# A change to a kernel

A Trainium2 kernel in raw Bass. Each change is traced through the code before it is run; then its result is given, and at the end why.

## The inputs

From the reference program:

~~~python
D_MODEL = 1024
BATCH = 1
SEQ = 1024
DEPTH = 2
DEC_BATCH = 8
DEC_SEQ = 8
PAST_LEN = 8192
PAGE_SIZE = 128
N_EVEN = (DEPTH + 1) // 2
N_ODD = DEPTH // 2
HEAD_DIM = 64
SB_HEADS = 8
SB_WIDTH = SB_HEADS * HEAD_DIM
SB_BLOCK = 128
SSM_WIDTH = D_MODEL // 2
SSM_GROUP = 16
SSM_GROUPS = SSM_WIDTH // SSM_GROUP
SSM_STATE = 64
DIL_PATTERNS = ((128, 1), (512, 4), (2048, 16))
DIL_HEADS = 4
DIL_WIDTH = DIL_HEADS * HEAD_DIM
DIL_BLOCK = 128
ML_HEADS = 4
ML_HEAD_DIM = 128
ML_WIDTH = ML_HEADS * ML_HEAD_DIM
ML_CHUNK = 64
D_FF = 4 * D_MODEL
ROPE_THETA = 10000.0
LN_EPS = 1e-5
DN_ALPHA = (2 * DEPTH) ** 0.25
DN_BETA = (8 * DEPTH) ** -0.25
EVEN_IN = 3 * SB_WIDTH + SSM_WIDTH
EVEN_OUT = SB_WIDTH + SSM_WIDTH
ODD_IN = 3 * len(DIL_PATTERNS) * DIL_WIDTH + 4 * ML_WIDTH + 2 * ML_HEADS
ODD_OUT = DIL_WIDTH + ML_WIDTH
kernel_name = "hybrid_sb_s5_dilated_mlstm_step"
~~~

The reference program's inputs, by name, type and shape:

~~~text
x_prompt: float32 [1, 1024, 1024]
x_sample: float32 [8, 8, 1024]
cache_sb_kv: float32 [1, 640, 128, 2, 8, 64]
state_ssm: float32 [1, 8, 2, 32, 64]
cache_dil0_kv: float32 [1, 8, 128, 2, 4, 64]
cache_dil1_kv: float32 [1, 8, 512, 2, 4, 64]
cache_dil2_kv: float32 [1, 8, 2048, 2, 4, 64]
state_mlstm_c: float32 [1, 8, 4, 128, 128]
state_mlstm_n: float32 [1, 8, 4, 128]
state_mlstm_m: float32 [1, 8, 4]
page_table: int32 [8, 64]
w_in_even: float32 [1, 1024, 2048]
w_out_even: float32 [1, 1024, 1024]
sb_bias: float32 [1, 8]
ssm_lambda_re: float32 [1, 32, 64]
ssm_lambda_im: float32 [1, 32, 64]
ssm_log_dt: float32 [1, 32]
ssm_b_re: float32 [1, 32, 64, 16]
ssm_b_im: float32 [1, 32, 64, 16]
ssm_c_re: float32 [1, 32, 16, 64]
ssm_c_im: float32 [1, 32, 16, 64]
ssm_d: float32 [1, 32, 16]
ssm_w_glu: float32 [1, 512, 512]
w_in_odd: float32 [1, 1024, 4360]
w_out_odd: float32 [1, 768, 1024]
mlstm_b_if: float32 [1, 2, 4]
ln_mix_g: float32 [2, 1024]
ln_mix_b: float32 [2, 1024]
ln_ffn_g: float32 [2, 1024]
ln_ffn_b: float32 [2, 1024]
ffn_w1: float32 [2, 1024, 4096]
ffn_w2: float32 [2, 4096, 1024]
~~~

## The kernel

This version passes the check below. Parts that the changes do not touch are left out, as marked.

~~~python
from contextlib import ExitStack
import numpy as np
import concourse.bass as bass
import concourse.mybir as mybir
F32 = mybir.dt.float32
I32 = mybir.dt.int32
F32R = mybir.dt.float32r
ALU = mybir.AluOpType
ACT = mybir.ActivationFunctionType
AX = mybir.AxisListType
P = 128
SEQ = 1024
DB, DS = 8, 8
NSMP = DB * DS
NT = SEQ + NSMP
D = 1024
KD = D // P
TT = 9
# ... lines 19 to 29 left out
def next_left(nc):
    return (nc._sbuf_addr_for_side("left") + 31) // 32 * 32
class Kernel:
    def __init__(self, nc, io, ctx):
        self.nc, self.io, self.ctx = nc, io, ctx
        self.ident = ctx.enter_context(nc.sbuf_tensor("ident", [P, P], F32))
        self.eps = ctx.enter_context(nc.sbuf_tensor("eps", [P, 1], F32))
        self.sems, self.late = [], []
        self.x = self.xT = None
        self.x_given = [io["x_prompt"][0, t * P:(t + 1) * P, :] for t in range(TT - 1)] + [io["x_sample"].rearrange("b s d -> (b s) d")]
# ... lines 40 to 46 left out
        return self.nc.alloc_sbuf_tensor_at(name, [P, KD, NT], F32R, offset=self.xT_at)
    def sem(self, name):
        self.sems.append(self.nc.alloc_semaphore(name))
        return self.sems[-1]
    def late_sem(self, name, value):
        sem = self.nc.alloc_semaphore(name)
# ... lines 53 to 56 left out
        self.sems = []
        self.nc.all_engine_barrier()
class HighWeights:
    def __init__(self, raw_at, first, second):
        self.raw_at, self.pieces = raw_at, (first, second)
# ... lines 62 to 65 left out
    def __init__(self, K, name, shape, source, side="right", at=None):
        self.K, self.source, self.ctx = K, source, ExitStack()
        if at is None:
            self.w = self.ctx.enter_context(K.nc.sbuf_tensor(name, shape, F32, side=side))
        else:
            self.w = K.nc.alloc_sbuf_tensor_at(name, shape, F32, offset=at)
        self.ready = K.nc.alloc_semaphore(name + "_ld")
    def start(self, sp):
        w = self.w[:, :, :] if len(self.w.shape) == 3 else self.w[:, :].rearrange("p (k n) -> p k n", n=self.source.shape[-1])
        sp.dma_start(w, self.source).then_inc(self.ready, 16)
# ... lines 76 to 79 left out
def load_exp_and_ln(nc):
    nc.scalar.add_instruction(mybir.InstLoadActFuncSet(name=nc.get_next_instruction_name(), act_func_set_id=EXP_AND_LN,
                                                       engine=mybir.EngineType.Activation, ins=[], outs=[]))
class Chain:
    def __init__(self, eng, sem, base=0):
        self.eng, self.sem, self.n, self.base = eng, sem, 0, base
    def __call__(self, ins):
        self.n += 1
        ins.then_inc(self.sem, 1)
        self.eng.wait_ge(self.sem, self.base + self.n)
# ... lines 90 to 93 left out
def turn_and_project(K, T, xH, xL, qT_at, uT_at):
    nc, io = K.nc, K.io
    w_in = io["w_in_even"][0].rearrange("(k p) n -> p k n", p=P)
    RING, PIECES, NB = 4, 4, 6
    PK = KD // PIECES
    with ExitStack() as ctx:
        sb = lambda name, shape, dt=F32: ctx.enter_context(nc.sbuf_tensor("pe_" + name, shape, dt))
        at = lambda name, offset, dt: nc.alloc_sbuf_tensor_at("pe_" + name, [P, KD, HALF], dt, offset=offset)
# ... lines 102 to 108 left out
        banks = [ctx.enter_context(nc.psum_tensor(f"pe_b{i}", [P, 512], F32)) for i in range(NB)]
# ... lines 110 to 278 left out
def stick_prompt(K, T, I, space):
    nc, io = K.nc, K.io
    NB = SEQ // P
# ... lines 282 to 285 left out
        sb = lambda name, shape: ctx.enter_context(nc.sbuf_tensor("sp_" + name, shape, F32))
# ... lines 287 to 292 left out
        loaded, cleared, logits, left, read, summed, weights, turned, out_done, out_copied, kept = (
            K.sem("sp_" + n) for n in ("ld", "clr", "lg", "left", "read", "sum", "w", "trn", "od", "oc", "kept"))
# ... lines 295 to 453 left out
    def __init__(self, K, ctx):
        self.K = K
        sb = lambda name, shape, dt=F32: ctx.enter_context(K.nc.sbuf_tensor("si_" + name, shape, dt, side="right"))
        self.table = sb("table", [1, DB * NPAGES], I32)
        self.bias, self.mask = sb("bias", [P, 1]), sb("mask", [P, 2, 4, NSMP])
        self.hmask, self.sel = sb("hmask", [P, 2, P]), sb("sel", [P, 4, 2 * DS])
        self.table_loaded, self.loaded, self.cleared = K.sem("si_tab"), K.sem("si_ld"), K.sem("si_clr")
        self.kv_loaded = [[K.sem(f"si_kv{i}_{b}") for b in range(2)] for i in range(SLOTS)]
        self.cache = K.io["cache_sb_kv"][0].rearrange("n (p r) c h d -> n p r (c h d)", r=2)
        self.kv = []
# ... lines 464 to 467 left out
        io = self.K.io
        sp.dma_start(self.table[:, :], io["page_table"].rearrange("b n -> (b n)").rearrange("(a n) -> a n", a=1)).then_inc(self.table_loaded, 16)
        for c, b, at, src in row_blocks():
# ... lines 471 to 475 left out
        for c, b, at, src in row_blocks():
# ... lines 477 to 493 left out
    nc, io = K.nc, K.io
    with ExitStack() as ctx:
        sb = lambda name, shape, dt=F32: ctx.enter_context(nc.sbuf_tensor("ss_" + name, shape, dt))
        more = sb("kv", [P, LOOSE, 4, 2 * HW])
        I.kv += [more[:, i] for i in range(LOOSE)]
        kv, kv_loaded, bias, mask, hmask, sel = I.kv, I.kv_loaded, I.bias, I.mask, I.hmask, I.sel
        kT = sb("kT", [P, 2, 4, 2, 2, PAIRS, 2])
        z, l, left = sb("z", [P, 2, 2 * PAGE]), sb("l", [P, 3, 2 * PAGE + 1]), sb("left", [P, 3, 2 * PAGE + 1])
# ... lines 502 to 506 left out
        pair = om[:, 0, :]
# ... lines 508 to 511 left out
        S = {n: K.sem("ss_" + n) for n in (
            "set", "qbd", "zn", "dve", "wn", "wnt", "wntc", "pvn", "newacc", "k_turned", "logits",
            "share", "kept", "summed", "weights", "w_turned", "wT_ready", "pv_done", "om", "sel", "out", "znc", "nkept", "nsh")}
# ... lines 515 to 735 left out
SG, SC, SS = 32, 16, 64
SJ = SG * SS // P
# ... lines 738 to 744 left out
LC = DS
# ... lines 746 to 749 left out
class SpaceInputs:
    def __init__(self, K, ctx):
        self.K = K
        sb = lambda name, shape: ctx.enter_context(K.nc.sbuf_tensor("s5i_" + name, shape, F32, side="right"))
        self.lam, self.ldt, self.ssm_d = sb("lam", [P, 2, SJ]), sb("ldt", [P, SJ]), sb("d", [P, 4])
        self.bn = sb("bn", [P, 2, SJ, SC])
        self.loaded = K.nc.alloc_semaphore("s5i_ld")
    LOADS = 7
    def load(self, sp):
        io, ld = self.K.io, self.loaded
        flat = lambda n: io[n][0].rearrange("g p -> (g p)").rearrange("(j p) -> p j", p=P)
        with self.K.nc.allow_non_contiguous_dma(reason="small"):
# ... lines 762 to 770 left out
    def __init__(self, K, I, ctx):
        self.K, self.I = K, I
        sb = lambda name, shape: ctx.enter_context(K.nc.sbuf_tensor("s5f_" + name, shape, F32))
        self.cf, self.pw = sb("cf", [P, 24, SJ]), sb("pw", [P, 2, LC + 1, SJ])
        self.bb, self.tmpb = sb("bb", [P, 2, SJ, SC]), sb("tmpb", [P, SJ, SC])
        self.E = K.xT[:, 4:8, :].rearrange("p a b -> p (a b)")[:, 0:2 * SJ * NCH].rearrange("p (r j k) -> p r j k", r=2, j=SJ)
        self.m8 = self.cf[:, 3, :]
        self.dt_set, self.lrdt_set, self.mag_set, self.red_set, self.trig_set, self.own = (
            K.sem("s5f_" + n) for n in ("dt", "lrdt", "mag", "red", "trig", "own"))
# ... lines 780 to 783 left out
        (dt, lrdt, mag, m8, den, rden, am1, t0, t1, t2, gr, gi, th, n_, red, ab, sn, cs_) = self.parts()
# ... lines 785 to 789 left out
        a.activation(m8, lrdt, ACT.Exp, scale=float(LC)).then_inc(self.mag_set, 1)
# ... lines 791 to 796 left out
        (dt, lrdt, mag, m8, den, rden, am1, t0, t1, t2, gr, gi, th, n_, red, ab, sn, cs_) = self.parts()
        lr, li, own = self.I.lam[:, 0, :], self.I.lam[:, 1, :], self.own
# ... lines 799 to 891 left out
    nc, io = K.nc, K.io
# ... lines 893 to 895 left out
        sb = lambda name, shape, dt=F32: ctx.enter_context(nc.sbuf_tensor("s5_" + name, shape, dt))
# ... lines 897 to 910 left out
        outs = work[0:2 * DB, 0, 0:SJ * P].rearrange("p (j s) -> p j s", j=SJ)
# ... lines 912 to 914 left out
        W = LC * SJ * SC
# ... lines 916 to 918 left out
        G = [g.rearrange("p (r n) -> p r n", r=2) for g in (work[:, 0, 0:2 * QUARTER * NCH],
                                                            cpad[:, :, :, :].rearrange("p r j c -> p (r j c)"))]
        banks = [ctx.enter_context(nc.psum_tensor(f"s5_b{i}", [P, 512], F32)) for i in range(8)]
        xb, kb, tb = banks[0:4], banks[4:6], banks[6:8]
        y_set = [banks[4:7], banks[0:3]]
        S = {n: K.sem("s5_" + n) for n in ("h0ld", "cld", "padz", "kz", "caz", "own", "wr", "wi",
                                           "cturn", "cS", "hturn", "h0", "wturn", "bT", "kd", "KT", "xd", "xc", "cat", "ca",
                                           "tapped", "rin", "pin", "scan", "pback", "Hset", "Hn", "yd", "yc", "lastr", "fin", "fturn", "osem", "sto")}
# ... lines 927 to 1081 left out
                    v.sem_inc(S["fin"], 1)
# ... lines 1083 to 1189 left out
    nc, io = K.nc, K.io
# ... lines 1191 to 1193 left out
        sb = lambda name, shape: ctx.enter_context(nc.sbuf_tensor("gp_" + name, shape, F32))
        wg, sq, y = T["wg"], sb("sq", [P, 4, NT]), sb("y", [P, 4, NT])
        banks = [ctx.enter_context(nc.psum_tensor(f"gp_b{i}", [P, 512], F32)) for i in range(8)]
        cubic, sig, gelu, done, gates, fin = (K.sem("gp_" + n) for n in ("cub", "sig", "gelu", "done", "gate", "fin"))
# ... lines 1198 to 1252 left out
def project_and_norm(K, tag, weights, kt, residual, gain, bias, high_part, low, ahead, given=None, high_w=None):
    nc, io = K.nc, K.io
    LAG = 2
    with ExitStack() as ctx:
        sb = lambda name, shape: ctx.enter_context(nc.sbuf_tensor(f"{tag}_{name}", shape, F32))
# ... lines 1258 to 1268 left out
        centred, scaled, normed, turned, high, split = (K.sem(f"{tag}_{n}") for n in ("cen", "scl", "nrm", "trn", "high", "low"))
# ... lines 1270 to 1453 left out
def feed_forward(K, tag, layer, xH, xL, first_w1, gain, bias, rows, ahead=None):
    nc, io = K.nc, K.io
    w1d = io["ffn_w1"][layer].rearrange("(k p) n -> p k n", p=P)
    w2d = io["ffn_w2"][layer].rearrange("(c f p) n -> c p f n", f=FC // P, p=P)
    UP, DOWN = KF * 3, 2 * TT
    flat = lambda ap: ap.rearrange("p a b -> p (a b)")
    HSLOTS = 3
    with ExitStack() as ctx:
        sb = lambda name, shape, dt=F32: ctx.enter_context(nc.sbuf_tensor(f"{tag}_{name}", shape, dt))
# ... lines 1463 to 1477 left out
        dn_b = [ctx.enter_context(nc.psum_tensor(f"{tag}_d{i}", [P, 512], F32)) for i in range(4)]
# ... lines 1479 to 1784 left out
WINDOWS = ((128, 1), (512, 4), (2048, 16))
DILH = 4
DW = DILH * HD
# ... lines 1788 to 1794 left out
    r, at = t * P // (SEQ // step), t * P % (SEQ // step)
    return slice(at * step + r, (at + P - 1) * step + r + 1, step)
def dilated_project(K, G, g, weights, ahead):
    nc, io = K.nc, K.io
# ... lines 1799 to 1802 left out
    with ExitStack() as ctx:
        sb = lambda name, shape: ctx.enter_context(nc.sbuf_tensor(tag + name, shape, F32))
# ... lines 1805 to 1812 left out
        v_b = [ctx.enter_context(nc.psum_tensor(f"{tag}ps_v{i}", [P, 512], F32)) for i in range(2)]
# ... lines 1814 to 1950 left out
def dilated_both(K, G, g, weights, ahead):
# ... lines 1952 to 1959 left out
    with ExitStack() as ctx:
        sb = lambda name, shape: ctx.enter_context(nc.sbuf_tensor(tag + name, shape, F32))
        ps = lambda name, shape: ctx.enter_context(nc.psum_tensor(f"{tag}ps_{name}", shape, F32))
# ... lines 1963 to 1997 left out
        with nc.Block() as block:
# ... lines 1999 to 2095 left out
            def _(v):
# ... lines 2097 to 2119 left out
                def scale(u):
# ... lines 2121 to 2231 left out
def last_prompt_and_rows(K, G, weights, next_weights, first_keys):
# ... lines 2233 to 2235 left out
    NTL, ZN = SEQ // P, 3
# ... lines 2237 to 2239 left out
    Mrow, cols, wold = G["Mrow"], G["cols"], G["wold"]
    with ExitStack() as ctx:
        sb = lambda name, shape: ctx.enter_context(nc.sbuf_tensor(tag + name, shape, F32))
        ps = lambda name, shape: ctx.enter_context(nc.psum_tensor(f"{tag}ps_{name}", shape, F32))
        z, pT = sb("z", [P, ZN, DILH, 2 * P]), sb("pT", [P, 2, DILH, 2 * P])
        mask = sb("mask", [P, 2 * P])
# ... lines 2246 to 2248 left out
        banks = [ps(f"r{i}", [P, 512]) for i in range(4)]
        mask_ld, logits, z_ready, m_ready, exps, probs, lse_ready, w_turned, pT_ready, out_done, o_copied, l_turned, l_copied, own, lg = (
# ... lines 2251 to 2256 left out
        wif, bif, selh = row("wif", [P, KD, 32 + MH]), row("bif", [MH, 2]), row("selh", [MH, MH, P])
        reset, x, l, B, g_, d0 = (row(n, [MH, NT]) for n in ("reset", "x", "l", "B", "g", "d0"))
        gs, before, end_m, ends, one, m_out, wo = (row(n, [MH, NSMP]) for n in ("gs", "bf", "em", "ends", "one", "mo", "wo"))
        R = row("R", [P, NT])
        ld, pe_s, dv, ac, st, zeroed = (K.sem("mr_" + n) for n in ("ld", "pe", "dv", "ac", "st", "zero"))
# ... lines 2262 to 2268 stand in the diff
            @block.sync
            def _(sp):
                sp.dma_start(mask[:, :], io["c_bandmask"][1]).then_inc(mask_ld, 16)
# ... lines 2272 to 2288 left out
            def _(pe):
# ... lines 2290 to 2321 left out
                def gates():
                    pe.wait_ge(ld, 96)
                    for n, (n0, nn) in enumerate(N_SLICES):
                        for k in range(KD):
                            mm = pe.matmul(banks[n][0:32 + MH, 0:nn], wif[:, k, :], K.xT[:, k, n0:n0 + nn],
                                           start=(k == 0), stop=(k == KD - 1))
                        mm.then_inc(pe_s, 1)
# ... lines 2329 to 2338 stand in the diff
                    pe.wait_ge(keys_kept, KEYS)
                    for t in range(TT):
                        r = rows_of(t)
                        pe.transpose(banks[t // 4][0:r, (t % 4) * P:(t % 4 + 1) * P], R[:, t * P:t * P + r], K.ident[:, :])
# ... lines 2343 to 2361 left out
            def _(v):
# ... lines 2363 to 2375 left out
                def scale(u):
# ... lines 2377 to 2502 left out
def dilated_combine(K, tag, oT, lse, cT, slices, beside=None):
    nc, io = K.nc, K.io
    ntok = cT.shape[2]
    with ExitStack() as ctx:
# ... lines 2507 to 2514 left out
        if beside:
            mkT, first_keys, w_keys, w_next = beside
            key_b = [ctx.enter_context(nc.psum_tensor(f"{tag}k{i}", [P, 512], F32)) for i in range(2)]
            keys_done, keys_kept, moved = (K.sem(tag + n) for n in ("kd", "kk", "mv"))
        with nc.Block() as block:
# ... lines 2520 to 2589 left out
            def _(pe):
# ... lines 2591 to 2600 left out
                for i, (pair, n0, nn) in enumerate(units):
                    if i >= 2:
                        pe.wait_ge(us, i - 1)
                    for g in range(3):
                        rows = slice(32 * g, 32 * g + DILH)
# ... lines 2606 to 2610 left out
MH, MD = 4, 128
# ... lines 2612 to 2616 left out
def mlstm_project(K, G, first_slab):
    nc, io = K.nc, K.io
    w_in = io["w_in_odd"][0].rearrange("(k p) n -> p k n", p=P)
    mqT, mkT, kn, ve, og = G["mqT"], G["mkT"], G["kn"], G["ve"], G["og"]
# ... lines 2621 to 2638 left out
    NB = 4
    groups = range(3)
    NK = P + NSMP
    NKV = 3 * DB
    per_class = [min(WINDOWS[g][1], DS) for g in groups]
    rows = [io[f"cache_dil{g}_kv"][0].rearrange("b (n r) s h d -> b n r s (h d)", r=WINDOWS[g][1]) for g in groups]
    scratch = [nc.dram_tensor(f"mp_q{g}", (NSMP, DW), F32, kind="Internal").ap() for g in groups]
    scores_at, turn_at, new_at, collect_at = [14, 23, 34], [18, 27, 42], [19, 28, 43], [23, 34, 53]
    value_units = [19, 20, 21, 22, 28, 30, 31, 33, 43, 46, 49, 52]
    SETS = 3
    with ExitStack() as ctx:
        sb = lambda name, shape: ctx.enter_context(nc.sbuf_tensor("mp_" + name, shape, F32))
        slab = [first_slab.w, sb("w1", [P, KD, MSLAB])]
        w_loaded = [first_slab.ready, K.sem("mp_w1l")]
        banks = [ctx.enter_context(nc.psum_tensor(f"mp_b{i}", [P, 512], F32)) for i in range(NB)]
# ... lines 2654 to 2660 stand in the diff
        s_ = sb("s", [P, 2, DB, DS, DILH])
        mask, z = sb("mask", [NSMP, 3, NK]), sb("z", [NSMP, DILH, NK])
        pn, on = sb("pn", [NSMP, DILH, NSMP]), sb("on", [P, 2, NSMP])
        free = 2 * DS * DW * 4
# ... lines 2665 to 2667 left out
        pT = [[pT0[:, 0:4], pT0[:, 4:8]], [pT1[0][:, :, :, :], pT1[1][:, :, :, :]], [pT2[:, 0:4], pT2[:, 4:8]]]
# ... lines 2669 to 2675 left out
        n_b = [s_bank[1 + i][0:NSMP, 0:2 * NSMP].rearrange("p (a k) -> p a k", a=2) for i in range(2)]
# ... lines 2677 to 2680 left out
        q_out, mask_ld, mult, red, pv = (K.sem("mp_" + n) for n in ("qo", "mk", "mu", "red", "pv"))
        k_ld, q_ld = ([K.sem(f"mp_{n}{i}") for i in range(SETS)] for n in ("kl", "ql"))
        v_ld = [K.sem(f"mp_vl{i}") for i in range(2)]
        raw, centred, exps, scaled, logs, lse_set, turned, l_turned, probs, lse_out, new_out, new_kept, fin, dv = (
            K.sem("mp_" + n) for n in ("raw", "cen", "exp", "scl", "log", "lse", "trn", "ltr", "prb", "lo", "no", "nk", "fin", "dv"))
        cleared, rows_ld, zeroed, masked, gathered = (K.sem("mp_" + n) for n in ("clr", "rld", "zero", "msk", "gat"))
        with nc.Block() as block:
            @block.sync
            def _(sp):
# ... lines 2690 to 2707 left out
                for j in range(4):
                    at = slice(QUAD * j, QUAD * (j + 1))
                    sp.dma_start(hm[at, :], io["c_hmask"][0:QUAD, 0:DW]).then_inc(rows_ld, 16)
# ... lines 2711 to 2716 stand in the diff
                p.wait_ge(ones, 1)
                for half in range(2):
                    p.memset(pT[1][half].rearrange("p b c r -> p (b c r)"), 0.0).then_inc(zeroed, 1)
# ... lines 2720 to 2902 left out
            def _(v):
# ... lines 2904 to 2923 left out
                def scale(g):
# ... lines 2925 to 2944 left out
                for w in range(4):
                    for b in range(DB):
# ... lines 2947 to 2953 left out
                        if w >= 1 and b == 3:
                            scale(w - 1)
                        if w >= 1 and b == 4:
                            log_sum(w - 1)
                        if n < NKV:
# ... lines 2959 to 2979 stand in the diff
        cs, ns, sns = (nc.alloc_sbuf_tensor_at(name, shape, F32, offset=kept_at + 4 * at) for name, shape, at in (
            ("mc_cs", [P, MH, P], 0), ("mc_ns", [MH, P], MH * P), ("ms_ns", [DB * MH, P], (MH + 1) * P)))
        rows = lambda name, shape: ctx.enter_context(nc.sbuf_tensor("ms_" + name, shape, F32))
# ... lines 2983 to 3006 stand in the diff
        with nc.Block() as block:
# ... lines 3008 to 3016 stand in the diff
                    sp.dma_start(craw[:, h % 2], io["state_mlstm_c"][0, :, h].rearrange("b v k -> v b k")).then_inc(cl[h % 2], 16)
# ... lines 3018 to 3033 stand in the diff
                running(4)
                running(5)
# ... lines 3036 to 3048 left out
            def _(pe):
                def scores(u):
                    c, h = units[u]
                    t = slice(c * P, (c + 1) * P)
                    if u >= 1:
                        pe.wait_ge(pr, u)
                    pe.matmul(s_b[:, 0, :], mkT[:, h, t], mqT[:, h, t], start=True, stop=True).then_inc(sc, 1)
# ... lines 3056 to 3074 stand in the diff
                        pe.wait_ge(hc, u)
                    pe.transpose(h_b[:, :], hg[:, u % 2, :], K.ident[:, :]).then_inc(ht, 1)
                def sample_scores(h):
# ... lines 3078 to 3083 left out
                    pe.matmul(ss_b[:, 0, :], mkT[:, h, SEQ:NT], mqT[:, h, SEQ:NT], start=True, stop=True)
                    pe.matmul(ss_b[:, 1, :], selh[:, h, 0:NSMP], Mrow[:, SEQ:NT], start=True, stop=True).then_inc(s_sc, 1)
                def state_in(h, q):
                    if q == 1:
                        pe.wait_ge(cin, 3 * h + 1)
                    else:
                        pe.wait_ge(cl[h % 2], 16 * (h // 2 + 1))
                        if h >= 1:
                            pe.wait_ge(co, 2 * h)
                    for b in range(4):
                        mm = pe.transpose(t_b[:, b, :], craw[:, h % 2, 4 * q + b, :], K.ident[:, :])
                    mm.then_inc(tin, 1)
                def sample_values(h):
                    pe.wait_ge(cin, 3 * h + 3)
                    pe.wait_ge(pre, h + 1)
                    pe.wait_ge(s_pr, h + 1)
                    for b in range(DB):
                        pe.matmul(sv_b[:, 1, :], qm[:, b, :], sCT[:, h % 2, b, :], start=(b == 0), stop=(b == DB - 1))
                    pe.matmul(sv_b[:, 0, :], spT[:, :], ve[0:NSMP, L, h, :], start=True, stop=True).then_inc(s_nd, 1)
# ... lines 3103 to 3108 stand in the diff
                    if i == 2:
                        pe.wait_ge(ur, 3 * h + 1)
                    for b in range(b0, b1):
                        mm = pe.matmul(su_b[i % 2][:, b - b0, :], kwm[:, b, :], ve[0:NSMP, L, h, :], start=True, stop=True)
# ... lines 3113 to 3116 left out
                def state_out(h, q):
                    if q == 1:
                        pe.wait_ge(co, 2 * h + 1)
                    else:
                        pe.wait_ge(ur, 3 * h + 3)
# ... lines 3122 to 3132 stand in the diff
                        new_states(sample_at(s, 8), 2)
                    if sample_at(s, 0) is not None:
                        sample_scores(sample_at(s, 0))
# ... lines 3136 to 3157 left out
            def _(p):
                def add_mask(c):
                    p.wait_ge(m_ld[c % RING], 16 * (c // RING + 1))
                    p.tensor_tensor(Mall[:, c % RING], Mall[:, c % RING], mask[:, :].unsqueeze(1).to_broadcast([P, MH, P]), ALU.add).then_inc(masked, 1)
# ... lines 3162 to 3167 left out
                def place_keys(h):
                    if h >= 1:
                        p.wait_ge(pd, 3 * h)
                    p.tensor_tensor(wsm[:, :], bmask[:, :], cols[0:NSMP, L, 3, h:h + 1].to_broadcast([NSMP, DB]), ALU.mult).then_inc(wsr, 1)
                    p.wait_ge(wsr, h + 1)
                    p.tensor_tensor(kwm[:, :, :], kn[0:NSMP, L, h * MD:(h + 1) * MD].unsqueeze(1).to_broadcast([NSMP, DB, P]),
                                    wsm[:, :].unsqueeze(2).to_broadcast([NSMP, DB, P]), ALU.mult).then_inc(kr, 1)
# ... lines 3175 to 3182 stand in the diff
                    c, h = units[u]
                    if h == 1 and 2 <= c + 1 < NCK:
                        add_mask(c + 1)
# ... lines 3186 to 3192 left out
            def _(v):
                step = Chain(v, dv)
                v.memset(CT[:, :, :].rearrange("p a b -> p (a b)"), 0.0).then_inc(c0, 1)
                def weights(u):
                    v.wait_ge(ex, u + 1)
                    v.wait_ge(sc, u + 1)
                    if u >= 2:
                        v.wait_ge(nd, u - 1)
                    v.scalar_tensor_tensor(pT[:, u % 2, :], s_b[:, 0, :], MD ** -0.5, e[:, u % 2, :], ALU.mult, ALU.mult).then_inc(pr, 1)
                def outputs(u):
                    c, h = units[u]
# ... lines 3204 to 3214 stand in the diff
                    step(v.reciprocal(f, d))
                    if u >= 2:
                        v.wait_ge(ht, u - 1)
                    v.scalar_tensor_tensor(hg[:, u % 2, :], n[:, 0:MD], f, og[:, c, h * MD:(h + 1) * MD], ALU.mult, ALU.mult).then_inc(hr, 1)
# ... lines 3219 to 3242 left out
                def add_states(h, i):
                    b0, b1 = GROUPS[i]
                    v.wait_ge(pd, 3 * h + i + 1)
                    v.tensor_tensor(sCT[:, h % 2, b0:b1, :], sCT[:, h % 2, b0:b1, :], su_b[i % 2][:, 0:b1 - b0, :], ALU.add).then_inc(ur, 1)
# ... lines 3247 to 3257 stand in the diff
                        keep_sums(sample_at(s, 8))
                    if sample_at(s, 1) is not None:
# ... lines 3260 to 3273 left out
            def _(a):
# ... lines 3275 to 3285 left out
                def keep_sample(h):
                    a.wait_ge(s_ht, h + 1)
                    a.activation(K.xT[:, 2 + h, SEQ:NT], sh_b[:, 0:NSMP], ACT.Copy).then_inc(s_hc, 1)
                def state_out(h, q):
                    if h >= 2 and q == 0:
# ... lines 3291 to 3297 stand in the diff
                        if s >= 2:
                            a.wait_ge(pr, s - 1)
                        a.activation(e[:, s % 2, :], Mall[:, c % RING, h, :], ACT.Exp, bias=cols[:, c, 0, h:h + 1], scale=-1.0).then_inc(ex, 1)
# ... lines 3301 to 3307 stand in the diff
                    if sample_at(s, 8) is not None:
                        keep_sample(sample_at(s, 8))
# ... lines 3310 to 3316 left out
                    if 1 <= s <= NU:
                        u = s - 1
                        c, h = units[u]
# ... lines 3320 to 3326 stand in the diff
                        a.wait_ge(ht, u + 1)
                        a.activation(K.xT[:, 2 + h, c * P:(c + 1) * P], h_b[:, :], ACT.Copy).then_inc(hc, 1)
                a.wait_ge(nin, 2)
                a.activation(sns[:, :], nTo_b, ACT.Copy).then_inc(s_sto, 1)
def program(nc, io):
    with ExitStack() as ctx:
        K = Kernel(nc, io, ctx)
        with ExitStack() as even:
# ... lines 3335 to 3367 left out
            with nc.sbuf_tensor("po0_wh1", [P, 4, D], F32R) as second:
# ... lines 3369 to 3384 left out
        kept, kept_at = ctx.enter_context(ExitStack()), next_left(nc)
        G["Mrow"], G["cols"], G["wold"] = (kept.enter_context(nc.sbuf_tensor(n, shape, F32)) for n, shape in (
            ("Mrow", [MH, NT]), ("cols", [P, TT, 4, MH]), ("wold", [P, MH, NE])))
        G["Mrow_kept"] = nc.dram_tensor("Mrow_kept", (MH, SEQ), F32, kind="Internal").ap()
        with ExitStack() as dil:
# ... lines 3390 to 3400 left out
            outs, sums, rest = G["oT_at"], G["lseT_at"], w2_at + 4 * KD * 2 * DW
# ... lines 3402 to 3411 left out
            right = nc._sbuf_addr_for_side("right")
            G["cT"] = odd.enter_context(nc.sbuf_tensor("cT", [P, 2, NT], F32, side="right"))
# ... lines 3414 to 3426 left out
        with ExitStack() as ml:
# ... lines 3428 to 3431 left out
            G["og_at"] = next_left(nc)
            G["og"] = sb("og", [P, TT, MW])
            mlstm_project(K, G, last_keys)
# ... lines 3435 to 3444 stand in the diff
        high, low = K.high_xT("xH1"), layer.enter_context(nc.sbuf_tensor("xL1", [P, KD, NT], F32R))
        w1 = first_w1(K, 1)
        with ExitStack() as split:
            high_w = HighWeights(po1_at, *(split.enter_context(nc.sbuf_tensor(f"po1_wh{i}", [P, 3, D], F32R)) for i in range(2)))
# ... lines 3449 to 3452 left out
        outs = [io["y_prompt"][0, t * P:(t + 1) * P, :] for t in range(TT - 1)] + [io["y_sample"].rearrange("b s d -> (b s) d")]
        feed_forward(K, "f1", 1, high[:, :, :], low[:, :, :], w1, io["ln_ffn_g"][1], io["ln_ffn_b"][1], outs)
        w1.close()
class FirstChunk(Ahead):
    def __init__(self, K, layer):
        super().__init__(K, f"w1_{layer}", [P, KD * FC], K.io["ffn_w1"][layer].rearrange("(k p) n -> p k n", p=P)[:, :, 0:FC], side="left")
        self.high_at = next_left(K.nc)
        self.high = self.ctx.enter_context(K.nc.sbuf_tensor(f"w1h_{layer}", [P, KD, FC], F32R, side="left"))
        self.low_at = next_left(K.nc)
        self.low = self.ctx.enter_context(K.nc.sbuf_tensor(f"w1l_{layer}", [P, KD, FC], F32R, side="left"))
        self.high_set, self.low_set, self.early = K.sem(f"w1h_{layer}"), K.sem(f"w1l_{layer}"), K.sem(f"w1e_{layer}")
        self.banks = [self.ctx.enter_context(K.nc.psum_tensor(f"up{layer}_{i}", [P, 512], F32)) for i in range(4)]
        self.next_source = K.io["ffn_w1"][layer].rearrange("(k p) n -> p k n", p=P)[:, :, FC:2 * FC]
# ... lines 3466 to 3495 left out
def constants():
# ... lines 3497 to 3517 left out
    own = [j <= i, (j <= i) & ((i - j) % (WINDOWS[2][1] // tile_step(2)) == 0)]
# ... lines 3519 to 3558 left out
~~~

## The check

Each version is built for the chip and then run in the instruction-level simulator with its race detector on. The run must end, and the outputs must be finite and agree with the reference within bounds. A version can fail by a data race, a semaphore race, a deadlock, NaN or inf, wrong values, a read of memory that it has not written, or a refusal by the build. The simulator fills memory that was never written with NaN and refuses most reads of bytes that still belong to an earlier tile.

## Change 1, to the kernel above

~~~diff
--- before.py
+++ after.py
@@ -2262,7 +2262,7 @@
         keys_done, keys_kept, KEYS = K.sem("mk_dn"), K.sem("mk_kp"), 6
         dv_at = {"decayed": DECAYED}
         def key_bank(j):
-            return banks[0 if j in (2, 4) else 3]
+            return banks[0 if j == 4 else 3]
         def chunks(ap, n):
             return (ap[:, 0:SEQ].rearrange("p (c t) -> p c t", t=P), ap[:, SEQ:NT].rearrange("p (c t) -> p c t", t=DS))[n]
         with nc.Block() as block:
@@ -2329,10 +2329,10 @@
                 def keys(j):
                     if j == 0:
                         pe.wait_ge(weights.ready, 16)
-                    if j == 2:
+                    if j == 4:
                         pe.wait_ge(dv, dv_at["decayed"])
                     if j >= 1:
-                        pe.wait_ge(keys_kept, j if j < 2 else j - 1)
+                        pe.wait_ge(keys_kept, j if j < 4 else j - 1)
                     keys_of_third(pe, key_bank(j), weights.w, P * (j // 3), K.xT, j % 3).then_inc(keys_done, 1)
                 def turn_rows():
                     pe.wait_ge(ac, 7)
@@ -2654,7 +2654,9 @@
         s_bank = [ctx.enter_context(nc.psum_tensor(f"mp_s{i}", [P, 512], F32)) for i in range(4)]
         done, copied, ones = K.sem("mp_done"), K.sem("mp_copied"), K.sem("mp_one")
         set_size = 4 * DS * DW
-        kc2, vc = sb("kc", [P, 2, DS * DW]), sb("vc", [P, 2, DS * DW])
+        kc2 = sb("kc", [P, 2, DS * DW])
+        early_rows = G["early_rows"] = EarlyRows(nc, next_left(nc) + 4096)
+        vc = sb("vc", [P, 2, DS * DW])
         kc = [kc2[:, 0, :], kc2[:, 1, :], nc.alloc_sbuf_tensor_at("mp_kc2", [P, DS * DW], F32, offset=G["kn_at"])[:, :]]
         qb = [nc.alloc_sbuf_tensor_at(f"mp_qb{i}", [P, DS * DW], F32, offset=at)[:, :]
               for i, at in enumerate((G["og_at"], G["og_at"] + set_size, G["kn_at"] + set_size))]
@@ -2711,6 +2713,8 @@
                     sp.dma_start(gather[at, DS * j:DS * (j + 1)], io["c_sel"][0:QUAD, 0:DS]).then_inc(rows_ld, 16)
                 for n in range(SETS, NKV):
                     keys(n)
+                sp.wait_ge(pv, len(value_units))
+                early_rows.start(sp, io, G["Mrow_kept"])
             @block.gpsimd
             def _(p):
                 p.memset(ve[:, :, :, MD:MD + 1], 1.0).then_inc(ones, 1)
@@ -2959,21 +2963,49 @@
                             reduce(n)
                 mask_heads(2)
                 finish(2)
+class EarlyRows:
+    RING = 4
+    def __init__(self, nc, at):
+        place = [at]
+        def table(name, shape):
+            t = nc.alloc_sbuf_tensor_at(name, shape, F32, offset=place[0])
+            place[0] += -(-4 * int(np.prod(shape[1:])) // 32) * 32
+            return t
+        self.Mall_at = at
+        self.Mall, self.mask = table("mc_Mall", [P, self.RING, MH, P]), table("mc_mask", [P, P])
+        self.nraw, self.selh = table("ms_nraw", [DB * MH, P]), table("ms_selh", [MH, MH, P])
+        self.smask, self.bmask = table("ms_mask", [NSMP, NSMP]), table("ms_bmask", [NSMP, DB])
+        self.end = place[0]
+        self.ld, self.s_ld = nc.alloc_semaphore("mc_ld"), nc.alloc_semaphore("ms_ld")
+        self.m_ld = [nc.alloc_semaphore(f"mc_m{c}") for c in range(self.RING)]
+    def running(self, sp, c, kept):
+        sp.dma_start(self.Mall[:, c % self.RING], kept[:, c * P:(c + 1) * P].partition_broadcast(P)).then_inc(self.m_ld[c % self.RING], 16)
+    def start(self, sp, io, kept):
+        self.running(sp, 0, kept)
+        sp.dma_start(self.mask[:, :], io["c_mlmask"]).then_inc(self.ld, 16)
+        self.running(sp, 1, kept)
+        sp.dma_start(self.nraw[:, :], io["state_mlstm_n"][0].rearrange("b h k -> (b h) k")).then_inc(self.s_ld, 16)
+        sp.dma_start(self.selh[:, :, :], io["c_selh"]).then_inc(self.s_ld, 16)
+        sp.dma_start(self.smask[:, :], io["c_mlmask_s"]).then_inc(self.s_ld, 16)
+        sp.dma_start(self.bmask[:, :], io["c_bmask"]).then_inc(self.s_ld, 16)
+        self.running(sp, 2, kept)
+        self.running(sp, 3, kept)
 def mlstm_states(K, G, ahead):
     nc, io = K.nc, K.io
     mqT, mkT, kn, ve, og, Mrow, cols, wold = (G[n] for n in ("mqT", "mkT", "kn", "ve", "og", "Mrow", "cols", "wold"))
     units = [(c, h) for c in range(NCK) for h in range(MH)]
     NU = len(units)
-    W, L, RING = MD + 1, TT - 1, 4
+    rows_in = G["early_rows"]
+    W, L, RING = MD + 1, TT - 1, rows_in.RING
     STEPS = NU + 5
     PER = NU // MH
     GROUPS = [(0, 3), (3, 6), (6, 8)]
     def sample_at(s, j):
-        h, off = divmod(s - j, PER)
+        h, off = divmod(s - 1 - j, PER)
         return h if off == 0 and 0 <= h < MH else None
     with ExitStack() as ctx:
         sb = lambda name, shape: ctx.enter_context(nc.sbuf_tensor("mc_" + name, shape, F32))
-        CT, mask, Mall = sb("CT", [P, MH, W]), sb("mask", [P, P]), sb("Mall", [P, RING, MH, P])
+        CT, mask, Mall = sb("CT", [P, MH, W]), rows_in.mask, rows_in.Mall
         e, pT, kw, hg = (sb(n, [P, 2, P]) for n in ("e", "pT", "kw", "hg"))
         nm, den = sb("nm", [P, 2, W]), sb("den", [P, 2, 2])
         kept_at = G["rows_at"] + 4 * 2 * DB * P
@@ -2983,24 +3015,33 @@
         sCT = rows("CT", [P, 2, DB, W])
         craw = nc.alloc_sbuf_tensor_at("ms_craw", [P, 2, DB, P], F32, offset=K.xT_at + 4 * 6 * NT)
         scs = nc.alloc_sbuf_tensor_at("ms_cs", [P, 2, DB, P], F32, offset=G["rows_at"])
-        nraw, nT, nTo = rows("nraw", [DB * MH, P]), rows("nT", [P, DB, MH]), rows("nTo", [P, DB, MH])
-        selh, smask, bmask = rows("selh", [MH, MH, P]), rows("mask", [NSMP, NSMP]), rows("bmask", [NSMP, DB])
+        nraw, nT, nTo = rows_in.nraw, rows("nT", [P, DB, MH]), rows("nTo", [P, DB, MH])
+        selh, smask, bmask = rows_in.selh, rows_in.smask, rows_in.bmask
         qm, kwm, wsm = rows("qm", [P, DB, NSMP]), rows("kwm", [NSMP, DB, P]), rows("wsm", [NSMP, DB])
         se, spT, shg, snm, sden = rows("e", [NSMP, NSMP]), rows("pT", [NSMP, NSMP]), rows("hg", [NSMP, P]), rows("nm", [NSMP, W]), rows("den", [NSMP, 2])
+        dsel, dt, dw = rows("dsel", [P, 2, P]), rows("dt", [P, NSMP]), rows("dw", [P, NSMP])
+        dmx, dex = rows("dmx", [DILH, NSMP]), [rows(f"de{g}", [DILH, NSMP]) for g in range(3)]
+        assert nc._sbuf_addr_for_side("left") <= rows_in.Mall_at and rows_in.end <= G["po1_at"]
         bank = lambda name, shape: ctx.enter_context(nc.psum_tensor(name, shape, F32))
-        s_b, n_b, u_b, h_b = bank("mc_s", [P, MH, P]), bank("mc_n", [P, 2, W]), bank("mc_u", [P, W]), bank("mc_h", [P, P])
+        s_b, h_b = bank("mc_s", [P, MH, P]), bank("mc_h", [P, P])
+        nu_b = [bank(f"mc_nu{i}", [P, 3, W]) for i in range(2)]
         t_b, sn_b = bank("ms_t", [P, 4, P]), bank("ms_sn", [P, 512])
         su_b = [bank(f"ms_u{i}", [P, 3, W]) for i in range(2)]
+        d_b = su_b[0][:, :, :].rearrange("p a w -> p (a w)")[:, 0:6 * NSMP].rearrange("p (a g n) -> p a g n", a=2, g=3)
+        d_ld, d_own, d_cen, d_exp, d_sum, d_log, d_nrm, d_w, d_br, d_done = (
+            K.sem("md_" + n) for n in ("ld", "own", "cen", "exp", "sum", "log", "nrm", "w", "br", "dn"))
         ss_b = sn_b[0:NSMP, 0:2 * NSMP].rearrange("p (a k) -> p a k", a=2)
         sv_b = sn_b[0:NSMP, 2 * NSMP:2 * NSMP + 2 * W].rearrange("p (a k) -> p a k", a=2)
         sh_b = sn_b[:, 2 * NSMP + 2 * W:3 * NSMP + 2 * W]
         nTo_b = sn_b[0:DB * MH, 2 * NSMP:2 * NSMP + P]
-        ld, sc, ex, er, pr, nd, hr, ht, hc, kwr, ud, cu, dv, fin, c_done, c0 = (
-            K.sem("mc_" + n) for n in ("ld", "sc", "ex", "er", "pr", "nd", "hr", "ht", "hc", "kw", "ud", "cu", "dv", "fin", "cd", "c0"))
+        ld, s_ld, m_ld = rows_in.ld, rows_in.s_ld, rows_in.m_ld
+        K.sems += [ld, s_ld, *m_ld]
+        sc, ex, er, pr, nd, hr, ht, hc, kwr, ud, cu, dv, fin, c_done, c0 = (
+            K.sem("mc_" + n) for n in ("sc", "ex", "er", "pr", "nd", "hr", "ht", "hc", "kw", "ud", "cu", "dv", "fin", "cd", "c0"))
         sto = K.late_sem("mc_sto", 48)
-        n_scaled, masked, dil_kept, m_ld = K.sem("mc_nsc"), K.sem("mc_masked"), K.sem("mc_dk"), [K.sem(f"mc_m{c}") for c in range(RING)]
-        s_ld, tin, cin, s_sc, ms_, s_ex, s_pr, s_nd, ur, s_hr, s_ht, s_hc, pre, to, co, s_sto, nin, kr, pd = (
-            K.sem("ms_" + n) for n in ("ld", "tin", "cin", "sc", "ms", "ex", "pr", "nd", "ur", "hr", "ht", "hc", "pre",
+        n_scaled, masked, dil_kept = K.sem("mc_nsc"), K.sem("mc_masked"), K.sem("mc_dk")
+        tin, cin, s_sc, ms_, s_ex, s_pr, s_nd, ur, s_hr, s_ht, s_hc, pre, to, co, s_sto, nin, kr, pd = (
+            K.sem("ms_" + n) for n in ("tin", "cin", "sc", "ms", "ex", "pr", "nd", "ur", "hr", "ht", "hc", "pre",
                                        "to", "co", "sto", "nin", "kr", "pd"))
         qz, wsr, nTr, nk, nTd = (K.sem("ms_" + n) for n in ("qz", "wsr", "nTr", "nk", "nTd"))
         cl, st = [K.sem("ms_cl0"), K.sem("ms_cl1")], [K.late_sem(f"ms_st{i}", 32) for i in range(2)]
@@ -3008,9 +3049,8 @@
             @block.sync
             def _(sp):
                 def running(c):
-                    if c >= RING:
-                        sp.wait_ge(ex, MH * (c - RING + 1))
-                    sp.dma_start(Mall[:, c % RING], G["Mrow_kept"][:, c * P:(c + 1) * P].partition_broadcast(P)).then_inc(m_ld[c % RING], 16)
+                    sp.wait_ge(ex, MH * (c - RING + 1))
+                    rows_in.running(sp, c, G["Mrow_kept"])
                 def state(h):
                     if h >= 2:
                         sp.wait_ge(tin, 2 * (h - 1))
@@ -3018,16 +3058,9 @@
                 def keep(h):
                     sp.wait_ge(co, 2 * (h + 1))
                     sp.dma_start(io["mlstm_c_sample"][0, :, h].rearrange("b v k -> v b k"), scs[:, h % 2]).then_inc(st[h % 2], 16)
-                sp.dma_start(mask[:, :], io["c_mlmask"]).then_inc(ld, 16)
-                running(0)
-                sp.dma_start(nraw[:, :], io["state_mlstm_n"][0].rearrange("b h k -> (b h) k")).then_inc(s_ld, 16)
-                sp.dma_start(selh[:, :, :], io["c_selh"]).then_inc(s_ld, 16)
-                sp.dma_start(smask[:, :], io["c_mlmask_s"]).then_inc(s_ld, 16)
-                sp.dma_start(bmask[:, :], io["c_bmask"]).then_inc(s_ld, 16)
-                running(1)
+                for g in range(3):
+                    sp.dma_start(dsel[32 * g:32 * g + DILH, :, :], io["c_selpair"]).then_inc(d_ld, 16)
                 state(0)
-                running(2)
-                running(3)
                 state(1)
                 sp.wait_ge(dil_kept, 1)
                 ahead.start(sp)
@@ -3056,19 +3089,19 @@
                 def values(u):
                     c, h = units[u]
                     t = slice(c * P, (c + 1) * P)
-                    if u >= 1:
-                        pe.wait_ge(er, u)
-                    else:
+                    if u >= 2:
+                        pe.wait_ge(er, u - 1)
+                        pe.wait_ge(cu, u - 1)
+                    if u == 0:
                         pe.wait_ge(c0, 1)
                     if u >= MH:
                         pe.wait_ge(cu, u - MH + 1)
-                    pe.matmul(n_b[:, 1, :], mqT[:, h, t], CT[:, h, :], start=True, stop=True)
+                    b = nu_b[u % 2]
+                    pe.matmul(b[:, 1, :], mqT[:, h, t], CT[:, h, :], start=True, stop=True)
+                    pe.wait_ge(kwr, u + 1)
+                    pe.matmul(b[:, 2, :], kw[:, u % 2, :], ve[:, c, h, :], start=True, stop=True).then_inc(ud, 1)
                     pe.wait_ge(pr, u + 1)
-                    pe.matmul(n_b[:, 0, :], pT[:, u % 2, :], ve[:, c, h, :], start=True, stop=True).then_inc(nd, 1)
-                    pe.wait_ge(kwr, u + 1)
-                    if u >= 1:
-                        pe.wait_ge(cu, u)
-                    pe.matmul(u_b[:, :], kw[:, u % 2, :], ve[:, c, h, :], start=True, stop=True).then_inc(ud, 1)
+                    pe.matmul(b[:, 0, :], pT[:, u % 2, :], ve[:, c, h, :], start=True, stop=True).then_inc(nd, 1)
                 def turn(u):
                     pe.wait_ge(hr, u + 1)
                     if u >= 1:
@@ -3103,6 +3136,7 @@
                 def new_states(h, i):
                     b0, b1 = GROUPS[i]
                     if i == 0:
+                        pe.wait_ge(d_done, 1)
                         pe.wait_ge(kr, h + 1)
                         if h >= 1:
                             pe.wait_ge(ur, 3 * h)
@@ -3122,11 +3156,21 @@
                     for b in range(4):
                         mm = pe.transpose(t_b[:, b, :], sCT[:, h % 2, 4 * q + b, 0:MD], K.ident[:, :])
                     mm.then_inc(to, 1)
+                def spread_dilated():
+                    pe.wait_ge(d_ld, 48)
+                    pe.wait_ge(d_w, 3)
+                    for pair in range(2):
+                        for g in range(3):
+                            at = slice(32 * g, 32 * g + DILH)
+                            mm = pe.matmul(d_b[:, pair, g, :], dsel[at, pair, :], dw[at, :], start=True, stop=True)
+                    mm.then_inc(d_br, 1)
                 for s in range(STEPS):
                     if s < NU:
                         scores(s)
                     if 1 <= s <= NU:
                         values(s - 1)
+                    if s == 3:
+                        spread_dilated()
                     if 3 <= s < NU + 3:
                         turn(s - 3)
                     if sample_at(s, 8) is not None:
@@ -3175,8 +3219,9 @@
                 p.memset(qm[:, :, :].rearrange("p a b -> p (a b)"), 0.0).then_inc(qz, 1)
                 p.wait_ge(ld, 16)
                 add_mask(0)
+                add_mask(1)
+                p.wait_ge(d_done, 1)
                 p.tensor_copy(K.xT[:, 0:2, :], G["cT"][:, :, :]).then_inc(dil_kept, 1)
-                add_mask(1)
                 p.wait_ge(qz, 1)
                 p.wait_ge(s_ld, 64)
                 for u in range(2, NU):
@@ -3204,11 +3249,11 @@
                     n = nm[:, u % 2, :]
                     v.wait_ge(nd, u + 1)
                     v.wait_ge(n_scaled, u + 1)
-                    v.tensor_tensor(n, n, n_b[:, 0, :], ALU.add).then_inc(er, 1)
+                    v.tensor_tensor(n, n, nu_b[u % 2][:, 0, :], ALU.add).then_inc(er, 1)
                     v.wait_ge(er, u + 1)
                     v.wait_ge(ud, u + 1)
                     v.wait_ge(c0, 1)
-                    v.scalar_tensor_tensor(CT[:, h, :], CT[:, h, :], wold[:, h, c:c + 1], u_b[:, :], ALU.mult, ALU.add).then_inc(cu, 1)
+                    v.scalar_tensor_tensor(CT[:, h, :], CT[:, h, :], wold[:, h, c:c + 1], nu_b[u % 2][:, 2, :], ALU.mult, ALU.add).then_inc(cu, 1)
                     d, f = den[:, u % 2, 0:1], den[:, u % 2, 1:2]
                     step(v.scalar_tensor_tensor(d, n[:, MD:W], -1.0, n[:, MD:W], ALU.mult, ALU.max))
                     step(v.tensor_tensor(d, d, cols[:, c, 2, h:h + 1], ALU.max))
@@ -3247,11 +3292,38 @@
                 def keep_sums(h):
                     v.wait_ge(ur, 3 * h + 3)
                     v.tensor_copy(nTo[:, :, h:h + 1], sCT[:, h % 2, :, MD:W]).then_inc(nk, 1)
+                own = Chain(v, d_own)
+                lses, outs, cs_ = G["lseTs"], G["oTs"], G["cT"][:, :, SEQ:NT]
+                def centre_dilated():
+                    own(v.tensor_tensor(dmx[:, :], lses[0][:, :], lses[1][:, :], ALU.max))
+                    own(v.tensor_tensor(dmx[:, :], dmx[:, :], lses[2][:, :], ALU.max))
+                    for g in range(3):
+                        v.tensor_tensor(lses[g][:, :], lses[g][:, :], dmx[:, :], ALU.subtract).then_inc(d_cen, 1)
+                def add_dilated():
+                    v.wait_ge(d_exp, 3)
+                    own(v.tensor_tensor(dmx[:, :], dex[0][:, :], dex[1][:, :], ALU.add))
+                    v.tensor_tensor(dmx[:, :], dmx[:, :], dex[2][:, :], ALU.add).then_inc(d_sum, 1)
+                def normalise_dilated():
+                    v.wait_ge(d_log, 1)
+                    for g in range(3):
+                        v.tensor_tensor(lses[g][:, :], lses[g][:, :], dmx[:, :], ALU.subtract).then_inc(d_nrm, 1)
+                def combine_dilated():
+                    v.wait_ge(d_br, 1)
+                    for pair in range(2):
+                        own(v.tensor_tensor(cs_[:, pair, :], outs[0][:, pair, :], d_b[:, pair, 0, :], ALU.mult))
+                        for g in (1, 2):
+                            own(v.tensor_tensor(dt[:, :], outs[g][:, pair, :], d_b[:, pair, g, :], ALU.mult))
+                            own(v.tensor_tensor(cs_[:, pair, :], cs_[:, pair, :], dt[:, :], ALU.add))
+                    v.sem_inc(d_done, 1)
+                beside = {0: add_dilated, 1: normalise_dilated, 4: combine_dilated}
+                centre_dilated()
                 for s in range(STEPS):
                     if 2 <= s < NU + 2:
                         outputs(s - 2)
                     if s < NU:
                         weights(s)
+                    if s in beside:
+                        beside[s]()
                     if sample_at(s, 8) is not None:
                         add_states(sample_at(s, 8), 1)
                         add_states(sample_at(s, 8), 2)
@@ -3291,7 +3363,18 @@
                         a.wait_ge(st[h % 2], 16 * (h // 2))
                     a.wait_ge(to, 2 * h + q + 1)
                     a.activation(scs[:, h % 2, 4 * q:4 * q + 4, :], t_b[:, :, :], ACT.Copy).then_inc(co, 1)
+                load_exp_and_ln(nc)
+                for g in range(3):
+                    a.wait_ge(d_cen, g + 1)
+                    a.activation(dex[g][:, :], G["lseTs"][g][:, :], ACT.Exp).then_inc(d_exp, 1)
                 for s in range(STEPS):
+                    if s == 1:
+                        a.wait_ge(d_sum, 1)
+                        a.activation(dmx[:, :], dmx[:, :], ACT.Ln).then_inc(d_log, 1)
+                    if s == 2:
+                        for g in range(3):
+                            a.wait_ge(d_nrm, g + 1)
+                            a.activation(dw[32 * g:32 * g + DILH, :], G["lseTs"][g][:, :], ACT.Exp).then_inc(d_w, 1)
                     if s < NU:
                         c, h = units[s]
                         a.wait_ge(masked, c + 1)
@@ -3301,7 +3384,7 @@
                         if s >= 2:
                             a.wait_ge(ud, s - 1)
                         a.activation(kw[:, s % 2, :], kn[:, c, h * MD:(h + 1) * MD], ACT.Copy, scale=cols[:, c, 3, h:h + 1]).then_inc(kwr, 1)
-                    if s == 0:
+                    if s == 1:
                         a.wait_ge(nin, 1)
                         a.activation(nT[:, :, :].rearrange("p b h -> p (b h)"), sh_b[:, 0:DB * MH], ACT.Copy).then_inc(nTr, 1)
                         a.wait_ge(nTr, 1)
@@ -3320,7 +3403,7 @@
                         a.wait_ge(nd, u + 1)
                         if u >= 2:
                             a.wait_ge(hr, u - 1)
-                        a.activation(nm[:, u % 2, :], n_b[:, 1, :], ACT.Copy, scale=cols[:, c, 1, h:h + 1]).then_inc(n_scaled, 1)
+                        a.activation(nm[:, u % 2, :], nu_b[u % 2][:, 1, :], ACT.Copy, scale=cols[:, c, 1, h:h + 1]).then_inc(n_scaled, 1)
                     if 3 <= s < NU + 3:
                         u = s - 3
                         c, h = units[u]
@@ -3435,10 +3518,9 @@
             last_keys.close()
             weights.close()
             K.next_stage()
-            dilated_combine(K, "dd_", G["oTs"], G["lseTs"], G["cT"][:, :, SEQ:NT], [(0, NSMP)])
             po1_at = (right - 4 * 6 * D) // 32 * 32
             weights = Ahead(K, "po1_w", [P, 6, D], io["w_out_odd"][0].rearrange("(k p) n -> p k n", p=P), at=po1_at)
-            G["rows_at"] = right
+            G["rows_at"], G["po1_at"] = right, po1_at
             mlstm_states(K, G, weights)
         kept.close()
         K.next_stage()
~~~

### Trace

1. The hunks in order.
- last_prompt_and_rows: `key_bank` drops the bank-0 use of j=2, and `keys(j)` moves the `decayed` wait from j=2 to j=4.
- mlstm_project: `EarlyRows` is placed by address over part of `vc`. The sync queue ends with `sp.wait_ge(pv, 12)` and `early_rows.start`.
- `EarlyRows`: six tables, with semaphores `ld`, `s_ld`, `m_ld[0..3]`.
- mlstm_states: those tables are taken over and `sample_at` moves one step later. `n_b`/`u_b` become `nu_b[2]`, and `d_b` is a view of `su_b[0]`. There are ten `md_` semaphores.
- Sync: early loads leave, `dsel` arrives.
- PE: `values` is reordered, `spread_dilated` added, and `new_states` waits `d_done`.
- Pool: `add_mask(1)` precedes the `d_done` wait and the cT copy.
- Vector and scalar: the dilated combine is interleaved, and the `nT` copy moves to s==1.
- program: the `dilated_combine` call goes and `po1_at` is kept.

2. Keys by hand. The banks for j=0..5 are 3,3,3,3,0,3. j=1 waits keys_kept 1, j=2 waits 2, and j=3 waits 3, so each frees bank 3 first. j=4 uses bank 0 after `decayed` and needs no bank-3 release; it waits 3. j=5 waits 4, which covers keys 3, the last user of bank 3. Six keys still reach KEYS=6 before `turn_rows`. The call sites are left out. The bank counts agree.

3. Where does EarlyRows lie? `next_left(nc) + 4096` is taken just before `vc` is allocated. `vc` is 2·2048·4 = 16384 bytes. The tables take 8192+512+512+2048+256+32 = 11552. They span offsets 4096 to 15648 of `vc`, wholly inside it. Only `vc` users matter in this stage.

`sp.wait_ge(pv, len(value_units))` waits 12, one for each value unit. The lines that raise `pv` are left out; its name and the twelve units fit the last reader of `vc`. `v_ld` writes precede those readers.

4. Do the semaphores survive the stage change? The early ones come from `nc.alloc_semaphore`, not `K.sem`, so they are not in `K.sems` at the project stage's `next_stage`. `K.sems += [ld, s_ld, *m_ld]` puts them there for the following clear. Counts: `ld` 16; `s_ld` 4·16 = 64, matching the pool's wait; `m_ld[c]` 16 each. `running(4)` waits ex 4 and raises `m_ld[0]` to 32, matching `16 * (c // RING + 1)`. DMA completion is order-free, but every such wait shown is a full count.

5. Space in mlstm_states. The printed left tensors come to about 26 KiB, against `w1`, 16 KiB of `kc` and 4096 bytes below Mall. The assert checks both ends. MSLAB is not printed, so the total cannot be formed.

6. PSUM: s_b, h_b, nu_b×2, t_b, sn_b, su_b×2 are eight banks, as many tensors as before. `nu_b` is 3·129·4 = 1548 bytes and fits a bank. If tensors were packed without bank padding, the old `h_b` would have run from 3596 to 4108, over a boundary, so padding is in use.

7. values, u=0: the `b[:,1]` matmul follows c0, `b[:,2]` follows kwr 1 and gives ud, `b[:,0]` follows pr 1 and gives nd. For u=2, er 1 and cu 1 mean vector has read both halves of bank 0. The scalar's read of `b[:,1]` precedes er through `n_scaled`. For u=31, er 30, cu 30 and cu 28 hold likewise.

Can scalar and vector meet in one bank? Scalar reads after nd; vector waits n_scaled first; the `b[:,2]` read comes after er. PE has left the bank by nd, since matmuls complete in order. CT is updated only after ud, which follows the CT-reading matmul. Each start=True group is a single matmul, so clearing the bank's bits costs nothing.

8. The dilated chain. `centre_dilated` waits through `own` before dmx is read, and d_cen reaches 3. Scalar's Exp raises d_exp to 3. Vector s=0, after weights(0), adds and raises d_sum. Scalar s=1 does Ln in place and raises d_log. Vector s=1 subtracts, d_nrm 3. Scalar s=2 writes dw at partitions 0, 32 and 64, d_w 3. PE s=3 spreads, d_br 1. Vector s=4 combines and raises d_done after every `own` wait.

The dmx rewrite follows its three readers through d_exp, and lses' second write follows the Exp reads. dsel and dw are read only in rows 32g..32g+3, all written; d_ld 48 covers three loads.

9. Is there a cycle? Scalar s=1 needs d_sum, hence ex 1 and sc 1, both earlier. Scalar s=2 needs vector s=1, hence ex 2 and sc 2. PE s=3 needs pr 3, kwr 3, cu 1 and d_w 3, all produced at step 2. Vector s=4 needs ht 1 from turn(0), which follows the spread at PE s=3. Scalar s=4 is chunk 1 and needs masked 2. The pool gives `add_mask(1)` before waiting d_done, so the move closes that cycle.

Pool work after d_done starts from vector s=4; `kr` is first needed by `new_states` at s=7. Other pool products, such as `pre`, are raised in left-out lines. The `nin` copy at scalar s=1 matches sample_scores(0) at PE s=1.

10. Does the shift lose the tail? For h=3, s = 25 + j, and STEPS = 37 allows j up to 11. Printed offsets are 0, 1 and 8. State output follows j=8 by a few steps; its exact offsets are left out. An offset of 12 would hang `keep(3)`; the printed code shows none.

11. su_b[0] as d_b: 2·3·64 = 384 of 387 columns. `new_states` i=0 waits d_done, closing reuse. Six matmuls with row starts 0, 32 and 64 write one bank × all quadrants. The Trainium skill's PSUM page warns that different row tiles into one bank collide on the chip and need synchronisation. Nothing stands between these six. Against that, matmuls start and complete in program order on the PE queue, and each writes its own 64 columns with no reader before d_br. Whether the simulator's detector models row-tile concurrency is not shown; this stays a risk.

12. cT, oTs and lseTs now live longer. The po1 weights end at `right`, where cT sits, but `ahead.start` waits dil_kept, after d_done and the copy. scs at rows_at is written only from state_out, long after step 4. craw fills xT rows 6 and 7 at once; where oTs and lseTs lie is left out.

13. Weighing: no printed line gives a certain failure. The remaining risks are the row tiles of step 11, the tail of step 10 and the unseen addresses of step 12. The riskiest new access is the early DMA into `vc`, closed by `sp.wait_ge(pv, len(value_units))`. The forecast is a pass; if it fails, an unordered access or bank conflict is likeliest.

Verdict before the run: it passes the check (chance of passing: 66 in 100).

### Result

The version failed with a data race.

~~~text
PsumBankConflict: PSUM bank conflict (core 0): PE WRITE(ms_u0) and the earlier PE WRITE(ms_u0) both use PSUM bank 6, partitions 0-31, and nothing orders them: the earlier instruction is PE instruction #15417 and engine PE is only synchronized with PE instructions through #15409. PSUM collision: two Tensor Engine matmuls from different row tiles (stationary operands at SBUF partitions 0 and 32, tiling mode 32x128) write the same PSUM bank quadrant (partitions 0-127 and 0-127) without ordering. The PE array runs different row tiles of one tiling mode concurrently; on trn2 this is NRT error 1004 (PSUM_COLLISION) at 4 or more fp32 columns per matmul and silently wrong sums at 1-2 columns.
Prior Instruction I-32394 :  PE Matmult wait:S[md_w]>=3 out=[dt.float32@ms_u0_set:[[387, 128], [1, 64]]] in=[dt.float32@ms_dw_set:[[64, 4], [1, 64]], dt.float32@ms_dsel_set:[[256, 4], [1, 128]]] start_tensor_calc=True stop_tensor_calc=True tile_size=(32, 128) tile_position=(0, 0) 
Current Instruction I-32395 :  PE Matmult out=[dt.float32@ms_u0_set+64:[[387, 128], [1, 64]]] in=[dt.float32@ms_dw_set+2048:[[64, 4], [1, 64]], dt.float32@ms_dsel_set+8192:[[256, 4], [1, 128]]] start_tensor_calc=True stop_tensor_calc=True tile_size=(32, 128) tile_position=(32, 0) 
~~~

## Trying a fix

Step 11 found this: I-32394 (`tile_position=(0, 0)`) and I-32395 (`(32, 0)`) are the g=0 and g=1 matmuls of `spread_dilated`, both writing `ms_u0`. One row tile suffices: `dex[g]` starts at partition 0 and is spent after `d_sum`, so it can hold the weights.

~~~diff
--- before.py
+++ after.py
@@ -3020,5 +3020,5 @@
         qm, kwm, wsm = rows("qm", [P, DB, NSMP]), rows("kwm", [NSMP, DB, P]), rows("wsm", [NSMP, DB])
         se, spT, shg, snm, sden = rows("e", [NSMP, NSMP]), rows("pT", [NSMP, NSMP]), rows("hg", [NSMP, P]), rows("nm", [NSMP, W]), rows("den", [NSMP, 2])
-        dsel, dt, dw = rows("dsel", [P, 2, P]), rows("dt", [P, NSMP]), rows("dw", [P, NSMP])
+        dsel, dt = rows("dsel", [DILH, 2, P]), rows("dt", [P, NSMP])
         dmx, dex = rows("dmx", [DILH, NSMP]), [rows(f"de{g}", [DILH, NSMP]) for g in range(3)]
         assert nc._sbuf_addr_for_side("left") <= rows_in.Mall_at and rows_in.end <= G["po1_at"]
@@ -3059,6 +3059,5 @@
                     sp.wait_ge(co, 2 * (h + 1))
                     sp.dma_start(io["mlstm_c_sample"][0, :, h].rearrange("b v k -> v b k"), scs[:, h % 2]).then_inc(st[h % 2], 16)
-                for g in range(3):
-                    sp.dma_start(dsel[32 * g:32 * g + DILH, :, :], io["c_selpair"]).then_inc(d_ld, 16)
+                sp.dma_start(dsel[:, :, :], io["c_selpair"]).then_inc(d_ld, 16)
                 state(0)
                 state(1)
@@ -3158,10 +3157,9 @@
                     mm.then_inc(to, 1)
                 def spread_dilated():
-                    pe.wait_ge(d_ld, 48)
+                    pe.wait_ge(d_ld, 16)
                     pe.wait_ge(d_w, 3)
                     for pair in range(2):
                         for g in range(3):
-                            at = slice(32 * g, 32 * g + DILH)
-                            mm = pe.matmul(d_b[:, pair, g, :], dsel[at, pair, :], dw[at, :], start=True, stop=True)
+                            mm = pe.matmul(d_b[:, pair, g, :], dsel[:, pair, :], dex[g][:, :], start=True, stop=True)
                     mm.then_inc(d_br, 1)
                 for s in range(STEPS):
@@ -3375,5 +3373,5 @@
                         for g in range(3):
                             a.wait_ge(d_nrm, g + 1)
-                            a.activation(dw[32 * g:32 * g + DILH, :], G["lseTs"][g][:, :], ACT.Exp).then_inc(d_w, 1)
+                            a.activation(dex[g][:, :], G["lseTs"][g][:, :], ACT.Exp).then_inc(d_w, 1)
                     if s < NU:
                         c, h = units[s]
~~~

All six matmuls now use row tile 0, where queue order is enough for their separate columns. The second Exp overwrites `dex` only after `d_sum`, raised after vector's last read of it, and `d_w` 3 precedes the PE reads. `d_ld` becomes 16 for one load, and without `dw` the left side shrinks by 256 bytes. The risk left is a fault hidden behind this one: the tail of the samples or the addresses of left-out tensors. Chance of passing: 83 in 100.

The patched version passed the check.

The pass bears out that all six matmuls can share row tile 0 and one bank, and that `dex` is free for the second Exp; the patched version was not run on a chip. The patch cures the collision and adds no wait. It gives up the concurrency of three row tiles, and keeps the combine inside `mlstm_states`. The smaller `dsel`, its single load and the loss of `dw` were not tested apart.

## Why change 1 failed

The Trainium skill's PSUM page decides it: different row tiles may not write one bank in the same quadrants at once, and software has to order them. Disjoint columns do not help. A chip is harmed too: the page measured error 1004 at 4 or more fp32 columns per matmul, and each matmul here writes 64. Before the change the combine ran in its own `dilated_combine` call; the lines that choose its banks are left out.

The trace in hindsight. Step 11 reached the place and the rule, then set against it program order on the PE queue and separate columns. Neither orders row tiles: the Trainium skill's TensorE page shows matmuls on different row groups overlapping, started about 4 ns apart. In-order completion leaves the streams concurrent.

Step 11 also left open whether the detector models this, though the rule was enough to forecast a conflict. Step 13 then ranked it as a risk and said that no printed line gives a certain failure; `at` and the single-bank `d_b` were both printed. It also called the early DMA into `vc` the riskiest new access, which was the wrong place: the patched version keeps that DMA and passed.

The failing run stopped before the tail of step 10 and could test the addresses of step 12 only in part. The patched version keeps both and passed. Step 7's remark on completion order holds, and those matmuls use full-height operands.

To carry over. When matmuls of one tiling mode run on different row tiles, check that they do not write the same PSUM bank in the same quadrant, or that a wait or an explicit drain separates them; otherwise move them to one row tile. Disjoint columns and PE program order do not suffice.
